# A change to a kernel

A Trainium2 kernel in Tile. Each change is traced through the code before it is run; then its result is given, and at the end why.

## The inputs

From the reference program:

~~~python
D_MODEL = 1024
BATCH = 1
SEQ = 256
DEPTH = 1
MEM_LEN = 256
EPS = 1e-6
FOX_HEADS = 8
FOX_HEAD_DIM = 64
FOX_WIDTH = FOX_HEADS * FOX_HEAD_DIM
FOX_BLOCK = 128
FORGET_BIAS_INIT = 3.0
GLA_HEADS = 4
GLA_KEY_DIM = 64
GLA_VAL_DIM = 128
GLA_QK_WIDTH = GLA_HEADS * GLA_KEY_DIM
GLA_V_WIDTH = GLA_HEADS * GLA_VAL_DIM
GLA_GATE_RANK = 16
GLA_GATE_TAU = 16.0
GLA_CHUNK = 64
MIX_WIDTH = FOX_WIDTH + GLA_V_WIDTH
IN_WIDTHS = (FOX_WIDTH, FOX_WIDTH, FOX_WIDTH, FOX_HEADS, GLA_QK_WIDTH, GLA_QK_WIDTH, GLA_V_WIDTH, GLA_V_WIDTH, GLA_GATE_RANK)
IN_PROJ_WIDTH = 3096
X_HEADS = 4
X_HEAD_DIM = 128
X_WIDTH = X_HEADS * X_HEAD_DIM
N_GROUPS = 4
EXPERTS_PER_GROUP = 4
N_EXPERTS = N_GROUPS * EXPERTS_PER_GROUP
TOP_K = 2
D_EXPERT = 512
MOE_BLOCK = 128
RESID_SCALE = 0.5
DEPTH_2 = 2
N_MIXERS = 3
GRID_W = 64
Q_BLOCK = 128
D_FF = 2816
FFN_RES = 0.5
DIFF_HEAD_DIM = 64
DIFF_HEADS = D_MODEL // (2 * DIFF_HEAD_DIM)
ROPE_THETA = 500000.0
ROPE_DIMS = DIFF_HEAD_DIM // 4
NA_WIN_H = 8
def setup_inputs(seed=0):
    out = dict(first_inputs(seed))
    for name, value in second_inputs(seed + 1).items():
        if name != "x":
            out[name + "_2"] = value
    return out
def setup_inputs(seed=0):
    import zlib
    import numpy as np
    out = dict(_drawn_inputs(seed))
    spreads = {}
    factors = {'mem_norm': 5.818,
     'b_alpha': 3.219,
     'fox_out_gain': 2.744,
     'gla_out_gain': 4.023,
     'cross_norm': 8.0,
     'moe_norm': 2.809,
     'b_router_group': 4.709,
     'b_router_expert': 4.803,
     'na_rpb_2': 2.717}
    for name, (base, spread) in spreads.items():
        noise = np.random.default_rng([zlib.crc32(name.encode()), seed]).standard_normal(out[name].shape)
        drawn = base * np.exp(spread * noise) if base else spread * noise
        out[name] = jnp.asarray(drawn.astype(out[name].dtype))
    for name, factor in factors.items():
        out[name] = (out[name] * factor).astype(out[name].dtype)
    return out
~~~

## The kernel

This version passes the check below. Parts that the changes do not touch are left out, as marked.

~~~python
from contextlib import ExitStack
import numpy as np
import concourse.bass as bass
import concourse.tile as tile
from concourse import mybir
F32 = mybir.dt.float32
I32 = mybir.dt.int32
U8 = mybir.dt.uint8
F32R = mybir.dt.float32r
AF = mybir.ActivationFunctionType
OP = mybir.AluOpType
AX = mybir.AxisListType
PSUM = bass.MemoryType.PSUM
D = 1024
NT = 2
HALVES = [slice(0, 512), slice(512, 1024)]
KT = 8
# ... lines 18 to 24 left out
RAW = ["extra"] * 5 + ["raw"] * 3 + ["wh", "wl"] * 3 + ["xth", "xtl"]
EARLY = ["xn", "gain"]
NOSYNC = mybir.DependencyInfo(mybir.DependencyClass.NoSync, mybir.DependencyReason.DATA)
class X:
    def __init__(self, net, by_tokens=False):
        self.net, self.p = net, net.parts()
        if by_tokens:
            self.h = [p.rearrange("p a b -> p (a b)").rearrange("p (t d) -> p t d", t=NT) for p in net.parts()]
        self.third = lambda: None
        self.r, self.hg = net.small.tile([128, NT], F32, tag="xr", name="xr"), []
    def rows(self):
        net, nc = self.net, self.net.nc
        ps = net.bank([256])
        for t in range(NT):
            d = net.base.tile([128, 128], F32, tag="diag", name="diag")
            ins = nc.gpsimd.tensor_scalar(out=d, in0=net.ident, scalar1=self.r[:, t:t + 1], scalar2=None, op0=OP.mult)
            net.after(ins, self.last)
            nc.tensor.matmul(ps[:, t * 128:(t + 1) * 128], lhsT=net.ones, rhs=d, start=True, stop=True)
        rows = net.base.tile([128, 320], F32, tag="rows", name="rows")[:, 0:256]
        nc.scalar.activation(out=rows, in_=ps, func=AF.Copy)
        return rows
class Net:
    def __init__(self, ctx, tc, a):
        self.tc, self.nc, self.a = tc, tc.nc, a
        self.extra, self.chunks, self.held = None, 0, None
        p = lambda name, bufs, **k: ctx.enter_context(tc.tile_pool(name=name, bufs=bufs, **k))
        self.const = p("const", 1)
        self.wraw = p("wraw", 3)
        self.whl = p("whl", 3)
        self.base = p("base", 2)
        self.small = p("small", 4)
        self.ps_acc = p("ps_acc", 4, space=PSUM)
        self.ps_mm = p("ps_mm", 4, space=PSUM)
        nc = self.nc
        self.ident = self.const.tile([128, 128], F32, name="ident")
        nc.sync.dma_start(out=self.ident, in_=a["c_ident"])
        self.ones = self.const.tile([128, 128], F32, name="ones")
        nc.vector.memset(self.ones, 1.0)
    def bank(self, shape):
        return self.ps_mm.tile([128] + shape, F32, tag="mm", name="bank")
    def wide(self, shape=[512]):
        return [self.ps_acc.tile([128] + shape, F32, tag="acc", name="acc") for _ in range(2)]
    def acc(self):
        return [self.wide() for _ in range(NT)]
    def bcast(self, row):
        n = row.shape[1]
        t = self.base.tile([128, D], F32, tag="gain", name="gain")[:, 0:n]
        self.nc.sync.dma_start(out=t, in_=row.partition_broadcast(128))
# ... lines 73 to 84 stand in the diff
            hi, lo = (self.whl.tile([128, n], F32R, tag="w" + c, name="w" + c) for c in "hl")
        for c in range(0, n, 512):
            q = slice(c, c + 512)
            nc.scalar.activation(out=hi[:, q], in_=raw[:, q], func=AF.Copy)
            last = nc.vector.tensor_tensor(out=lo[:, q], in0=raw[:, q], in1=hi[:, q].bitcast(F32), op=OP.subtract)
        self.held = last.ins.name
        return hi, lo
    def split(self, hi, lo, src):
        self.nc.scalar.activation(out=hi, in_=src, func=AF.Copy)
        self.nc.vector.tensor_tensor(out=lo, in0=src, in1=hi.bitcast(F32), op=OP.subtract)
    def rstd(self, ss, n, d, scale=1.0, out=None, post=None):
        eng = self.nc.gpsimd
        m, y, t, q, r = self.rstd_tiles(n)
        def affine(o, i, mul, add):
            eng.tensor_scalar(out=o, in0=i, scalar1=mul, scalar2=add, op0=OP.mult, op1=OP.add)
        def product(o, *by):
            i = by[0]
            for v in by[1:]:
                self.last = eng.tensor_tensor(out=o, in0=i, in1=v, op=OP.mult)
                i = o
        affine(m, ss, 0.5 / d, 0.5 * EPS)
        affine(y, m.bitcast(I32), -0.5, GUESS)
        y = y.bitcast(F32)
        product(t, y, y, m)
        affine(t, t, -1.0, 1.5)
        product(r, y, t)
        product(t, r, r, m)
        affine(q, t, 1.5 * scale, -2.5 * scale)
        product(q, q, t)
        eng.tensor_scalar(out=q, in0=q, scalar1=1.875 * scale, scalar2=None, op0=OP.add)
        out = r if out is None else out
        product(out, r, q, *([] if post is None else [post]))
        return out
    def rstd_tiles(self, n):
        return [self.small.tile([128, 8], I32 if tag == "rs_y" else F32, tag=tag, name=tag)[:, 0:n] for tag in ("rs_m", "rs_y", "rs_t", "rs_q", "rs_r")]
    def rstd1(self, sums, scale=1.0, out=None, late=None, by=None):
        eng = self.nc.gpsimd
        m, y, t, q, r = self.rstd_tiles(1)
        def op(o, i, by, to, mul=OP.mult, add=OP.add):
            return eng.tensor_scalar(out=o, in0=i, scalar1=by, scalar2=to, op0=mul, op1=add)
        pre = 0.5 / D
        if late is not None:
            pre = self.small.tile([128, 1], F32, tag="pre", name="pre")
            op(pre, late, late, 0.5 / D, add=OP.mult)
# ... lines 129 to 137 left out
        out = r if out is None else out
        by = late if by is None else by
        self.last = op(out, r, q, by, add=OP.bypass if by is None else OP.mult)
        return out
    def norms_both(self, x, hs, after=None):
        ss = self.small.tile([128, NT], F32, tag="ssb", name="ssb")
        for t in range(NT):
            self.sumsq(hs[t], ss[:, t:t + 1])
            if after is not None:
                self.tc.add_manual_dep(self.squared.ins, after, NOSYNC, reason="can wait for the first products")
        self.rstd(ss, NT, D, out=x.r)
        x.last = self.last
    def sumsq(self, src, ss=None):
        nc = self.nc
        if ss is None:
            ss = self.small.tile([128, 1], F32, tag="ss", name="ss", bufs=8)
        junk = self.base.tile([128, D], F32, tag="junk", name="junk", bufs=1)[:, 0:src.shape[-1]]
        self.squared = nc.scalar.activation(out=junk, in_=src, func=AF.Square, accum_out=ss)
# ... lines 156 to 158 left out
    def transpose_half(self, xn, x, t, half):
# ... lines 160 to 165 left out
        self.split(x[0][:, q, s], x[1][:, q, s], tp)
    def enter(self, x, t, h, g):
        hg = self.base.tile([128, D], F32, tag="xn", name="hg")
        x.hg.append(hg)
        for cs in HALVES:
            self.nc.vector.tensor_tensor(out=hg[:, cs], in0=h[:, cs], in1=g[:, cs], op=OP.mult)
        return lambda: self.turn(hg, x, t)
    def turn(self, hg, x, t):
        for c in range(2):
            self.transpose_half(hg, x.p, t, c)
    def norms(self, x, t, h, late=None, by=None):
        self.rstd1([self.sumsq(h)], out=x.r[:, t:t + 1], late=late, by=by)
        x.last = self.last
    def leave(self, hs, ys, post, g, late, at):
        nc, w = self.nc, self.work
        x = X(self, self.moe_next) if g.shape[0] == 128 else None
        if x is not None:
            hg = x.hg = [self.base.tile([128, D], F32, tag="xn", name="hg") for _ in range(NT)]
        if post is not None:
            gain, scale, by = post
            if x is not None:
                for t in range(NT):
                    nc.vector.tensor_tensor(out=hg[t], in0=hs[t], in1=g, op=OP.mult)
                nc.vector.tensor_tensor(out=g, in0=gain, in1=g, op=OP.mult)
        def close(t):
            h, y = hs[t], ys[t]
            if post is None:
                for c, cs in enumerate(HALVES):
                    nc.vector.tensor_tensor(out=h[:, cs], in0=h[:, cs], in1=y[c], op=OP.add)
                    if x is not None:
                        nc.vector.tensor_tensor(out=hg[t][:, cs], in0=h[:, cs], in1=g[:, cs], op=OP.mult)
                return lambda: None
            f = self.rstd1([self.sumsq(v) for v in y], scale, late=None if by is None else by.r[:, t:t + 1])
            made = []
            for by_, tag in [(g, "ygg"), (gain, "yg")] if x is not None else [(gain, "yg")]:
                v = w.tile([128, D], F32, tag=tag, name=tag, bufs=1)
                for c, cs in enumerate(HALVES):
                    nc.vector.tensor_tensor(out=v[:, cs], in0=y[c], in1=by_[:, cs], op=OP.mult)
                made.append(v)
            last = None
            if x is not None:
                for cs in HALVES:
                    last = nc.vector.scalar_tensor_tensor(out=hg[t][:, cs], in0=made[0][:, cs], scalar=f, in1=hg[t][:, cs], op0=OP.mult, op1=OP.add)
            def rest():
                for cs in HALVES:
                    ins = nc.vector.scalar_tensor_tensor(out=h[:, cs], in0=made[-1][:, cs], scalar=f, in1=h[:, cs], op0=OP.mult, op1=OP.add)
                    if last is not None:
                        self.after(ins, last)
            return rest
        def out(t, rest):
            rest()
            if x is not None:
                self.norms(x, t, hs[t])
                return
            for cs in HALVES:
                nc.sync.dma_start(out=g[t * 128:(t + 1) * 128, cs], in_=hs[t][:, cs])
        rest = close(0)
        for n, piece in enumerate(late):
            for c in range(2):
                if x is not None and at[c] == n:
                    self.transpose_half(hg[0], x.p, 0, c)
            piece()
        if x is None:
# ... lines 229 to 233 left out
        def second():
            self.turn(hg[1], x, 1)
            out(1, last)
        x.second = second
# ... lines 238 to 240 left out
    def mm3(self, out, w, x, first, last):
        nc = self.nc
        nc.tensor.matmul(out, lhsT=w[0], rhs=x[0], start=first, stop=False)
        nc.tensor.matmul(out, lhsT=w[0], rhs=x[1], start=False, stop=False)
        nc.tensor.matmul(out, lhsT=w[1], rhs=x[0], start=False, stop=last)
    def ffn(self, x, hs, i, which, nxt):
# ... lines 247 to 251 left out
        def load(m):
            if m not in ups:
                ups[m] = [w.rearrange("p (k j c) -> p k j c", k=KT, j=2) for w in self.weights(gu[m])]
        def load_down(m):
            if m not in downs:
                dn = [w.rearrange("p (k c) -> p k c", k=2) for w in self.weights(wd[m // 2], 2)]
                downs[m], downs[m + 1] = ([w[:, j, :] for w in dn] for j in range(2))
        def u_parts():
            return [self.work.tile([128, 256], F32R, tag="u" + c, name="u" + c, bufs=5) for c in "hl"]
# ... lines 261 to 268 left out
        def first(m, t):
# ... lines 270 to 279 left out
            def turn():
                tp = self.bank([128])
                nc.tensor.transpose(tp, u, self.ident)
                self.split(us[m][0][:, ts], us[m][1][:, ts], tp)
            if pending:
                pending.pop()()
            pending.append(turn)
        for t in range(NT):
            for m in range(lead):
                if t == 0 and m == lead - 1:
                    x.second()
                first(m, t)
            if t == 0:
                x.third()
        rows = x.rows()
        g1 = self.bcast(self.a["norm_g"][i, 1 if which == 1 else 5:][0:1])
        g2 = self.gain(nxt)
        for m in range(lead, MF):
# ... lines 298 to 304 left out
            nc.vector.tensor_tensor(out=s, in0=ps[:, 0, :], in1=rows, op=OP.mult)
# ... lines 306 to 309 left out
            self.split(us[m][0], us[m][1], u)
# ... lines 311 to 316 left out
        return self.finish(hs, ys, (g1, 0.5, x), g2, down, range(MF - tail, MF), range(MF - tail, MF), us[MF - 1][0][:, 0:1].bitcast(F32))
# ... lines 318 to 320 left out
    def finish(self, hs, ys, post, g, product, first, second, seen=None, at=(3, 4), whole=False):
        if self.next_func is not None and seen is not None:
            self.ready(self.next_func, seen)
        first, second = list(first), list(second)
        for ms in (first[:-1], first[-1:]):
# ... lines 326 to 328 left out
        n = (len(second) + 1) // 2
        late = [(c, ms) for c in range(2) for ms in (second[:n], second[n:])]
# ... lines 331 to 333 left out
        return self.leave(hs, ys, post, g, late + [lambda: None], at)
    def weights4(self, srcs, k, stage=None):
        out = []
        for src in srcs:
            wh, wl = (w.rearrange("p (k c) -> p k c", k=k) for w in self.weights(src, stage))
            out += [(wh[:, j, :], wl[:, j, :]) for j in range(k)]
        return out
    def by_tokens(self, x, w, t):
# ... lines 342 to 344 left out
        ps = self.bank([w[0][0].shape[-1]])
# ... lines 346 to 348 left out
    def lead_tm(self, x, chunks, put, lead=3):
        w = {}
        def one(c, t):
            if c not in w:
                w[c] = self.weights(chunks[c])
            put(c, t, self.by_tokens(x, w[c], t))
        for t in range(NT):
            for c in range(lead):
                if t == 0 and c == lead - 1:
                    x.second()
# ... lines 359 to 367 left out
        wh, wl = (v.rearrange("p (k j c) -> p k j c", k=KT, j=n) for v in w)
# ... lines 369 to 372 left out
    def out_rows(self, ys, t, y, k, w, first, last, halves):
        ts = slice(t * 128, (t + 1) * 128)
        for c in halves:
            cs = HALVES[c]
            self.mm3(ys[t][c], (y[0][:, k, ts], y[1][:, k, ts]), (w[0][:, cs], w[1][:, cs]), first, last)
    def neighborhood(self, x, hs, nxt):
        nc, a = self.nc, self.a
        v = self.work.tile([128, NT, D], F32, tag="v", name="v", bufs=1)
# ... lines 381 to 384 left out
        rows = x.rows()
        y = self.parts()
        ys = self.acc()
        g1, g2 = self.bcast(a["norm_g"][1, 3:][0:1]), self.gain(nxt)
        st = [dict() for _ in range(8)]
        wo = []
        def project(p):
# ... lines 392 to 394 left out
            qk = self.project_fm(x, self.weights(a["na_qk"][p]))
            d["q"] = self.work.tile([128, 256], F32, tag="qT", name="qT")
            d["k"] = self.work.tile([128, 256], F32, tag="kT", name="kT")
            nc.vector.scalar_tensor_tensor(out=d["q"], in0=qk[:, 0, :], scalar=0.125, in1=rows, op0=OP.mult, op1=OP.mult)
            nc.vector.tensor_tensor(out=d["k"], in0=qk[:, 1, :], in1=rows, op=OP.mult)
# ... lines 400 to 424 left out
        def turn(p):
            pr = st[p]["pr"]
            st[p]["pt"] = [self.probs_t(lambda t, j: pr[:, t, h, j * 128:(j + 1) * 128]) for h in range(2)]
        def values(p):
# ... lines 429 to 432 left out
            self.split(y[0][:, p, :], y[1][:, p, :], ot)
# ... lines 434 to 440 left out
        for p in range(8):
            turn(p)
# ... lines 443 to 450 left out
            elif p < 4 and p:
# ... lines 452 to 455 left out
        return self.finish(hs, ys, (g1, 1.0, None), g2, output, (6, 7), range(4, 8), y[0][:, 7, 0:1].bitcast(F32))
    def probs_t(self, block, tiles=((0, 0), (0, 1), (1, 0), (1, 1))):
# ... lines 458 to 466 left out
    def differential(self, x, hs, nxt):
        nc, a = self.nc, self.a
        v = self.work.tile([128, NT, D], F32, tag="v", name="v", bufs=1)
        wv = {}
        def project_v(c, t):
            if c not in wv:
                wv[c] = self.weights(a["diff_v"][c])
            nc.scalar.activation(out=v[:, t, c * 256:(c + 1) * 256], in_=self.by_tokens(x, wv[c], t), func=AF.Copy, scale=x.r[:, t:t + 1])
        lv = self.work.tile([128, 4, 64], F32, tag="lv", name="lv", bufs=1)
        nc.sync.dma_start(out=lv.rearrange("p a b -> p (a b)"), in_=a["diff_lambda"].partition_broadcast(128))
        lj = self.work.tile([128, 2, 64], F32, tag="lj", name="lj", bufs=1)
        ls = self.work.tile([128, 2], F32, tag="ls", name="ls", bufs=1)
        for j in range(2):
            nc.vector.tensor_tensor_reduce(out=lj[:, j, :], in0=lv[:, 2 * j, :], in1=lv[:, 2 * j + 1, :], scale=1.0, scalar=0.0, op0=OP.mult, op1=OP.add, accum_out=ls[:, j:j + 1])
        le = self.work.tile([128, 2], F32, tag="le", name="le", bufs=1)
        nc.scalar.activation(out=le, in_=ls, func=AF.Exp)
        nlam = self.work.tile([128, 1], F32, tag="nlam", name="nlam", bufs=1)
        nc.vector.scalar_tensor_tensor(out=nlam, in0=le[:, 1:2], scalar=-LAM_INIT, in1=le[:, 0:1], op0=OP.add, op1=OP.subtract)
        subln = self.work.tile([128, 1], F32, tag="subln", name="subln", bufs=1)
        nc.sync.dma_start(out=subln, in_=a["diff_subln"])
        rope = self.small.tile([128, NT, 32], F32, tag="rope", name="rope", bufs=1)
        nc.sync.dma_start(out=rope, in_=a["c_rope"])
        turned = []
        def rope_by(t):
            if t not in turned:
                turned.append(t)
# ... lines 493 to 495 left out
        g1, g2 = self.bcast(a["norm_g"][0, 3:][0:1]), self.gain(nxt)
        wo = []
        qkT = {}
        def project(which, g, t):
            if (which, g) not in qkT:
                st[g]["w", which] = self.weights(a["diff_qk"][which, g])
                qkT[which, g] = self.work.tile([128, 2, 256], F32, tag=f"dT{which}", name=f"dT{which}")
            ps = self.by_tokens(x, st[g]["w", which], t)
            r = self.work.tile([128, 4, 64], F32, tag="rot", name="rot", bufs=4)
# ... lines 505 to 513 left out
        def turn(which, g, t):
            tp = self.bank([2, 128])
            for h in range(2):
                nc.tensor.transpose(tp[:, h, :], st[g][which, t][:, h * 128:(h + 1) * 128], self.ident)
            nc.scalar.activation(out=qkT[which, g][:, :, t * 128:(t + 1) * 128], in_=tp, func=AF.Copy)
        def scores(h):
# ... lines 520 to 529 left out
            for c in range(2):
                nc.vector.reduce_max(out=mx[:, 2 * c:2 * c + 2], in_=sc[c], axis=AX.X)
# ... lines 532 to 570 left out
        x.second()
        project_v(0, 0)
        x.third()
        turn(0, 0, 0)
        project(0, 0, 1)
        turn(1, 0, 0)
        project(1, 0, 1)
        turn(0, 0, 1)
        project_v(0, 1)
        turn(1, 0, 1)
        for g in range(3):
# ... lines 582 to 591 left out
            turn(0, g + 1, 0)
# ... lines 593 to 596 left out
            turn(0, g + 1, 1)
            probs(h + 1)
            values(h)
            turn(1, g + 1, 0)
# ... lines 601 to 603 left out
            turn(1, g + 1, 1)
# ... lines 605 to 625 left out
        heads(3)
        output(3, 1)
        return self.finish(hs, ys, (g1, 1.0, None), g2, output, (6, 7), range(4, 8), y[0][:, 7, 0:1].bitcast(F32))
    def heads_t(self, o, y, ks, gain):
        nc, n = self.nc, o.shape[2]
        tp = self.bank([n, 256])
        for t in range(NT):
            for i in range(n):
                nc.tensor.transpose(tp[:, i, t * 128:(t + 1) * 128], o[:, t, i, :], self.ident)
        nc.scalar.activation(out=y[0][:, ks], in_=tp, func=AF.Copy, scale=gain)
        nc.vector.scalar_tensor_tensor(out=y[1][:, ks], in0=tp, scalar=gain, in1=y[0][:, ks].bitcast(F32), op0=OP.mult, op1=OP.subtract)
    def norm_scale(self, o, n, d, scale=1.0, by=None):
        nc = self.nc
        pre = None
        if by is not None:
            pre = self.small.tile([128, n], F32, tag=f"hpre{n}", name="hpre")
            nc.gpsimd.tensor_tensor(out=pre, in0=by, in1=by, op=OP.mult)
        sq = self.base.tile([128, D], F32, tag="junk", name="sq", bufs=1)[:, :n * d].rearrange("p (h d) -> p h d", h=n)
        ss = self.small.tile([128, n], F32, tag=f"hss{n}", name="hss")
        for c in range(0, n, 4):
            nc.scalar.activation(out=sq[:, c:c + 4], in_=o[c // 4], func=AF.Square)
            nc.vector.reduce_sum(out=ss[:, c:c + 4], in_=sq[:, c:c + 4], axis=AX.X)
        if pre is not None:
            nc.gpsimd.tensor_tensor(out=ss, in0=ss, in1=pre, op=OP.mult)
        return self.rstd(ss, n, d, scale, post=by)
    def copy(self, out, in_):
        self.flip = not getattr(self, "flip", False)
        if self.flip:
            self.nc.scalar.activation(out=out, in_=in_, func=AF.Copy)
        else:
            self.nc.vector.tensor_copy(out=out, in_=in_)
    def memory(self, mem):
        nc, a = self.nc, self.a
        x = X(self)
        g = self.base.tile([128, D], F32, tag="gain", name="gain")
# ... lines 661 to 672 stand in the diff
            nc.scalar.activation(out=self.xv[:, t, c * 256:(c + 1) * 256], in_=self.by_tokens(x, w[c], t), func=AF.Copy, scale=x.r[:, t:t + 1])
        def keys(c):
            ps = self.project_fm(x, self.weights(a["xk"][c]))
            if not rows:
                rows.append(x.rows())
            nc.vector.tensor_tensor(out=self.xk[:, 2 * c:2 * c + 2, :], in0=ps, in1=rows[0][:, None, :].to_broadcast([128, 2, 256]), op=OP.mult)
        x.values, x.keys = values, keys
        return x
    def cross(self, x, hs, nxt):
        nc, a = self.nc, self.a
        scale = 128 ** -0.5
        g2 = self.gain(nxt)
        q = self.work.tile([128, 4, 256], F32, tag="xq", name="xq", bufs=1)
        y = self.parts()
        st = [None] * 4
        rows = None
        ys = self.acc()
        wo = []
        def project(c):
            nonlocal rows
            ps = self.project_fm(x, self.weights(a["xq"][c]))
            rows = rows or x.rows()
            nc.vector.tensor_tensor(out=q[:, 2 * c:2 * c + 2, :], in0=ps, in1=rows[:, None, :].to_broadcast([128, 2, 256]), op=OP.mult)
        def scores(h):
            sc = self.bank([NT, 256])
            for t in range(NT):
                nc.tensor.matmul(sc[:, t, :], lhsT=q[:, h, t * 128:(t + 1) * 128], rhs=self.xk[:, h, :], start=True, stop=True)
            mx = self.small.tile([128, 2], F32, tag="mx2", name="mx2")
            sm = self.small.tile([128, 2], F32, tag="sm2", name="sm2")
            nm = self.small.tile([128, 2], F32, tag="nm2", name="nm2")
            e = self.work.tile([128, NT, 256], F32, tag="xp", name="xp", bufs=4)
            nc.vector.reduce_max(out=mx, in_=sc, axis=AX.X)
            nc.vector.tensor_scalar(out=nm, in0=mx, scalar1=-scale, scalar2=None, op0=OP.mult)
            for t in range(NT):
                nc.scalar.activation(out=e[:, t, :], in_=sc[:, t, :], func=AF.Exp, scale=scale, bias=nm[:, t:t + 1], accum_out=sm[:, t:t + 1])
# ... lines 708 to 711 left out
        def values(h):
            ot, pt = self.bank([256]), st[h]
            for j in range(NT):
                nc.tensor.matmul(ot, lhsT=self.xv[:, j, h * 128:(h + 1) * 128], rhs=pt[:, j, :], start=j == 0, stop=j == NT - 1)
            self.split(y[0][:, h, :], y[1][:, h, :], ot)
# ... lines 717 to 723 left out
        x.second()
# ... lines 725 to 741 left out
        return self.finish(hs, ys, None, g2, output, (2, 3), range(4), at=(1, 2), whole=True)
    def log_sigmoid(self, x, n):
        nc = self.nc
        e = self.base.tile([128, D], F32, tag="junk", name="lsig", bufs=1)[:, :n]
# ... lines 746 to 749 left out
    def hybrid(self, x, hs, mem, nxt):
        nc, a = self.nc, self.a
        one = lambda shape, name, dt=F32: self.work.tile(shape, dt, tag=name, name=name, bufs=1)
        two = lambda shape, tag, name=None: self.work.tile(shape, F32, tag=tag, name=name or tag)
        def const(shape, name, src):
            t = one(shape, name)
            nc.sync.dma_start(out=t, in_=src)
            return t
        def logits():
            ps = self.project_fm(x, self.weights(a["mix_small"]), 1)
            nc.vector.tensor_tensor(out=lg[0:40], in0=ps[0:40, 0, :], in1=rows[0:40], op=OP.mult)
# ... lines 761 to 780 left out
        def gla_project(g):
            ps = self.project_fm(x, self.weights(a["mix_gqk"][g]))
            nc.vector.scalar_tensor_tensor(out=gq[:, g, :], in0=ps[:, 0, :], scalar=0.125, in1=rows, op0=OP.mult, op1=OP.mult)
            nc.vector.tensor_tensor(out=gk[:, g, :], in0=ps[:, 1, :], in1=rows, op=OP.mult)
# ... lines 785 to 838 left out
        def gla_finish():
            ps, f = gst["f"]
            for t in range(NT):
                gst[t] = o = two([128, 4, 128], "hn", "go")
                for h in range(4):
                    nc.vector.scalar_tensor_tensor(out=o[:, h, :], in0=ps[t][:, h, :], scalar=f[:, 4 * t + h:4 * t + h + 1], in1=sg[:, t, h * 128:(h + 1) * 128], op0=OP.mult, op1=OP.mult)
        def gla_turn(t):
# ... lines 846 to 849 left out
            self.split(y[0][:, 4:8, ts], y[1][:, 4:8, ts], tp)
        st = [dict() for _ in range(4)]
        spans = [slice(256, 384), slice(0, 256)]
        def fox_project(p):
            ps = self.project_fm(x, self.weights(a["mix_fqk"][p]))
            st[p]["q"], st[p]["k"] = q, k = two([128, 256], "qT"), two([128, 256], "kT")
            nc.vector.scalar_tensor_tensor(out=q, in0=ps[:, 0, :], scalar=0.125, in1=rows, op0=OP.mult, op1=OP.mult)
            nc.vector.tensor_tensor(out=k, in0=ps[:, 1, :], in1=rows, op=OP.mult)
# ... lines 858 to 881 left out
            nc.vector.tensor_scalar(out=nm, in0=mx, scalar1=-1.0, scalar2=None, op0=OP.mult)
            for h in range(2):
                for t in range(NT):
                    i, s = 2 * t + h, spans[t]
                    nc.scalar.activation(out=e[:, h, s], in_=e[:, h, s], func=AF.Exp, bias=nm[:, i:i + 1], accum_out=sm[:, i:i + 1])
            st[p]["rs"] = rs = self.small.tile([128, 4], F32, tag="rs", name="rs")
            nc.vector.reciprocal(out=rs, in_=sm)
        def fox_turn(p):
            e = st[p]["e"]
            at_ = {(0, 0): 256, (1, 0): 0, (1, 1): 128}
            st[p]["pt"] = [self.probs_t(lambda t, j: e[:, h, at_[t, j]:at_[t, j] + 128], tiles=((0, 0), (1, 0), (1, 1))) for h in range(2)]
        def fox_values(p):
            ps = self.bank([NT, 2, 64])
            for h in range(2):
                pt = st[p]["pt"][h]
                for t in range(NT):
                    for j in range(t + 1):
                        hd = 2 * p + h
                        nc.tensor.matmul(ps[:, t, h, :], lhsT=pt[:, j, t * 128:(t + 1) * 128], rhs=fv[:, j, hd * 64:(hd + 1) * 64], start=j == 0, stop=j == t)
            ps = ps.rearrange("p t h d -> p (t h) d")
            st[p]["f"] = ps, self.norm_scale([ps], 4, 64, by=st[p]["rs"])
        def fox_finish(p):
            ps, f = st[p]["f"]
            st[p]["o"] = o = two([128, 4, 64], "fo")
            nc.vector.tensor_tensor(out=o, in0=ps, in1=f[:, :, None].to_broadcast([128, 4, 64]), op=OP.mult)
        def fox_heads(p):
            o = st[p]["o"].rearrange("p (t h) d -> p t (h d)", t=NT)
            self.heads_t(o[:, :, None, :], y, slice(p, p + 1), fg[:, p:p + 1])
        wo = {}
        def output(k, t, halves=(0, 1)):
            c = k // 2
            if c not in wo:
                wo[c] = self.weights4([a["mix_out"][c]], 2)
            self.out_rows(ys, t, y, k, wo[c][k % 2], k == 4, k == 3, halves)
        def pair():
# ... lines 917 to 926 stand in the diff
        self.norms_both(x, hs)
        mem.values(1, 1)
        x.second()
        rows = x.rows()
        lg = two([128, 256], "qT", "lg")
        logits()
        gq, gk = one([128, 2, 256], "gq"), one([128, 2, 256], "gk")
        gla_project(0)
        tri = const([128, 256], "tri", a["c_tri"])
        bias = const([128, 264], "mixb", a["mix_bias"].partition_broadcast(128))
        up = const([16, 256], "alup", a["alpha_up"])
        la = one([128, NT, 264], "la")
        gates()
        mem.keys(0)
        gla_project(1)
        b, cpos, cneg = one([128, 2, 256], "glab"), one([8, 256], "cpos"), one([8, 256], "cneg")
        sums()
        lmask = one([128, 8, 128], "lmask", U8)
        lm = self.base.tile([128, D], F32, tag="junk", name="lm", bufs=1)
        nc.sync.dma_start(out=lm, in_=a["c_levels"].rearrange("p a b -> p (a b)"))
        nc.gpsimd.tensor_copy(out=lmask.rearrange("p a b -> p (a b)"), in_=lm)
        at = one([128, NT, 4, 128], "glaat")
        nc.gpsimd.memset(at, 0.0)
        across = one([128, 4, 128], "glaac")
        gg = self.bcast(a["gla_gain"])
        fg = const([128, 4], "foxg", a["fox_gain"])
        cmask = const([128, 384], "cmask", a["c_causal"])
        gv, sg, fv = (one([128, NT, 512], n) for n in ("gv", "sg", "fv"))
        mem.keys(1)
        level(0)
        project(0, gv, 0)
        level(1)
        project(0, gv, 1)
        level(2)
        project(1, sg, 0, AF.Silu)
        project(1, sg, 1, AF.Silu)
        level(3)
        project(2, fv, 0)
        level(4)
        project(2, fv, 1)
# ... lines 967 to 1011 left out
        return self.finish(hs, ys, None, self.gain(nxt), output, (2, 3), (1, 2, 3), at=(1, 2))
    def first_of_max(self, v, order, tag):
        nc = self.nc
        mx = self.work.tile([128, NT], F32, tag=tag + "m", name=tag + "m")
        nc.vector.reduce_max(out=mx, in_=v, axis=AX.X)
# ... lines 1017 to 1020 left out
        nc.vector.reduce_max(out=top, in_=eq, axis=AX.X)
        nc.vector.tensor_tensor(out=eq, in0=eq, in1=top[:, :, None].to_broadcast([128, NT, 4]), op=OP.is_equal)
        return eq, mx
    def ranks(self, v, before, tag):
        nc = self.nc
        shape = [128, NT, 4, 4]
        gt, eq = (self.work.tile(shape, F32, tag=tag + c, name=tag + c, bufs=1) for c in "ge")
        those, this = v[:, :, None, :].to_broadcast(shape), v[:, :, :, None].to_broadcast(shape)
        nc.vector.tensor_tensor(out=eq, in0=those, in1=this, op=OP.is_equal)
        nc.vector.tensor_tensor(out=gt, in0=those, in1=this, op=OP.is_gt)
        nc.vector.tensor_tensor(out=eq, in0=eq, in1=before[:, None].to_broadcast(shape), op=OP.mult)
        nc.vector.tensor_tensor(out=gt, in0=gt, in1=eq, op=OP.add)
        rank = self.work.tile([128, NT, 4], F32, tag=tag + "r", name=tag + "r", bufs=1)
        nc.vector.reduce_sum(out=rank, in_=gt, axis=AX.X)
        return rank
    def route(self, x):
        nc, a, w = self.nc, self.a, self.work
        small = lambda shape, name, dt=F32: w.tile([128] + shape, dt, tag=name, name=name, bufs=1)
        raw = self.base.tile([128, 320], F32, tag="rows", name="router")[:, 0:160].rearrange("p (k c) -> p k c", k=KT)
        nc.sync.dma_start(out=raw, in_=a["router"].rearrange("p (k c) -> p k c", k=KT))
        wr = self.base.tile([128, 320], F32R, tag="rows", name="router").rearrange("p (k c) -> p k c", k=KT)
        self.split(wr[:, :, 0:20], wr[:, :, 20:40], raw)
        bias = small([20], "rbias")
        nc.sync.dma_start(out=bias, in_=a["router_bias"].partition_broadcast(128))
        order, before = small([4], "rorder"), small([4, 4], "rbefore")
# ... lines 1046 to 1049 left out
        for t in range(NT):
            if t:
                x.second()
# ... lines 1053 to 1061 left out
        for t in range(NT):
            self.split(x.h[0][:, t, :], x.h[1][:, t, :], x.hg[t])
# ... lines 1064 to 1068 left out
        nc.vector.reduce_sum(out=ex, in_=le.rearrange("p t g j -> p t j g"), axis=AX.X)
# ... lines 1070 to 1085 left out
        nc.vector.reduce_max(out=full, in_=cp, axis=AX.X)
        pos = small([NT, 16], "rpos")
        nc.vector.tensor_tensor(out=pos, in0=pp, in1=mask, op=OP.mult)
        def gates():
# ... lines 1090 to 1092 left out
            one, two, second = (small([NT, 4], "rk" + c) for c in "12s")
# ... lines 1094 to 1096 left out
            nc.vector.reduce_max(out=l1, in_=ex, axis=AX.X)
            nc.vector.tensor_tensor(out=second, in0=ex, in1=two, op=OP.mult)
            nc.vector.reduce_sum(out=e2, in_=second, axis=AX.X)
# ... lines 1100 to 1102 left out
            nc.vector.reduce_sum(out=pg, in_=v4, axis=AX.X)
# ... lines 1104 to 1116 left out
    def moe(self, x, hs, nxt):
        nc, a, w = self.nc, self.a, self.work
        self.tri = w.tile([128, 256], F32, tag="uT", name="tri", bufs=1)
        nc.sync.dma_start(out=self.tri, in_=a["c_tri"])
        self.iota = w.tile([128, SLOTS], F32, tag="iota", name="iota", bufs=1)
# ... lines 1122 to 1125 left out
        def rest(n, gr=None):
            with self.tc.If(over > SLOTS * n):
                later = w.tile([128, NT, 16], F32, tag="later", name="later", bufs=1)
# ... lines 1129 to 1131 left out
                for t in range(NT):
                    for c, cs in enumerate(HALVES):
                        nc.vector.tensor_tensor(out=hs[t][:, cs], in0=hs[t][:, cs], in1=ys[t][c], op=OP.add)
# ... lines 1135 to 1138 left out
        follows = nxt.shape[0] == 1
        gains = []
        def spread(j, cs):
            if not gains:
                for row in (a["final_norm"], nxt)[:1 + follows]:
                    gains.append(self.base.tile([128, D], F32, tag="gain", name="gain"))
# ... lines 1145 to 1154 left out
        x = X(self) if follows else None
        def add(t):
            for c, cs in enumerate(HALVES):
                nc.vector.tensor_tensor(out=hs[t][:, cs], in0=hs[t][:, cs], in1=ys[t][c], op=OP.add)
            if x is not None:
                self.enter(x, t, hs[t], g2)()
        def close(t):
            h = hs[t]
            r = self.rstd1([self.sumsq(h)])
            if x is not None and t == 0:
                nc.vector.tensor_tensor(out=h, in0=h, in1=g1, op=OP.mult)
                self.norms(x, t, h, r)
                nc.vector.tensor_scalar(out=h, in0=h, scalar1=r, scalar2=None, op0=OP.mult)
            else:
                nc.vector.scalar_tensor_tensor(out=h, in0=h, scalar=r, in1=g1, op0=OP.mult, op1=OP.mult)
                if x is not None:
                    self.norms(x, t, h, by=r)
            if x is None:
# ... lines 1173 to 1175 left out
        if x is None:
            add(1)
            close(1)
        else:
            x.second, x.third = lambda: add(1), lambda: close(1)
        return x
    def fetcher(self, srcs):
        got, tags = [], []
        held = {"w": self.held, "x": self.routed, "g": self.routed}
        first = len(RAW + EARLY)
        while len(tags) < len(srcs):
            tags += RAW + EARLY if len(tags) + 2 * first < len(srcs) else RAW
        late = ["xth", "xtl"] + ["extra"] * 5
        tags[len(srcs) - 2 * len(late):] = late * 2
        def fetch(n, i=0):
            while len(got) <= n:
                tag, src = tags[len(got)], srcs[len(got)]
                pool = {"e": self.extra, "r": self.wraw, "w": self.whl, "x": self.base, "g": self.base}[tag[0]]
                size = D if tag in EARLY else 2 * D
                parts = []
                for c in range(0, 2 * D, size):
                    t = pool.tile([128, size], F32, tag=tag, name="chunk")
                    step = D if len(got) + 4 >= len(srcs) else size
                    for q in range(0, size, step):
                        ins = self.nc.sync.dma_start(out=t[:, q:q + step], in_=src[:, c + q:c + q + step])
                    if held.get(tag[0]) and len(got) < first:
                        self.tc.add_manual_dep(ins.ins, held[tag[0]], NOSYNC, reason="after the last that the products before need of these")
                    parts += [t[:, q:q + D] for q in range(0, size, D)]
                got.append(parts)
            return got[n][i]
        fetch(first - 1)
        return fetch
    def experts(self, ys, x, gr, pos, fetch, aside=None):
        nc, a, w = self.nc, self.a, self.work
        S = SLOTS
        st = {}
        def chunks(p, part, c, k):
            name = ("eg", "eu", "ed")[part]
            out = []
            for j in range(2):
                for i in range(2):
                    if fetch:
                        t = fetch(12 * p + 4 * part + 2 * c + j, i)
                    else:
                        t = self.base.tile([128, D], F32, tag="junk", name="chunk", bufs=1)
                        nc.sync.dma_start(out=t, in_=a[name][2 * p + j, c][:, i * D:(i + 1) * D])
                    out += [(j, i * k // 2 + n, v) for n, v in enumerate(t.rearrange("p (k c) -> k p c", k=k // 2))]
            return sorted(out, key=lambda v: v[1]) if fetch else out
        def gather(q):
            one = w.tile([128, NT, 4, S], F32R, tag="one", name="one", bufs=1)
# ... lines 1226 to 1228 left out
            g = w.tile([128, KT, 4, S], F32, tag="gT", name="gT", bufs=1)
# ... lines 1230 to 1239 left out
            def rest():
# ... lines 1241 to 1244 left out
                for j in range(4):
                    rows = slice(S * (j % 2), S * (j % 2) + S)
                    for t in range(NT):
                        nc.tensor.matmul(gp[rows, j // 2, :], lhsT=one[:, t, j, :].bitcast(F32), rhs=gr[:, t, 4 * q + j, :], start=t == 0, stop=t == NT - 1)
# ... lines 1249 to 1262 left out
        def gate_up(p, rest):
            g = st["g", p]
            ps = []
            for part in range(2):
# ... lines 1267 to 1274 left out
                ps.append(b)
            gs = st["s", p]
            s = w.tile([128, 512], F32, tag="silu", name="silu", bufs=1)
# ... lines 1278 to 1280 left out
        def turn(p):
            tp = self.bank([4, 128])
            for k in range(4):
                nc.tensor.transpose(tp[:, k, :], st["u", p][:, k * 128:(k + 1) * 128], self.ident)
            u = w.tile([128, 4, 128], F32, tag="uT", name="uT", bufs=1)
            self.copy(u, tp)
            st["u", p] = u
        def down(p):
# ... lines 1289 to 1291 left out
                for j, k, wt in chunks(p, 2, c, 2):
                    for i in range(2):
                        nc.tensor.matmul(b[i][S * j:S * j + S], lhsT=u[:, 2 * c + k, S * j:S * j + S], rhs=wt[:, i * 512:(i + 1) * 512], start=c + k == 0, stop=c + k == 2)
            yy = []
            for i in range(2):
                yh = w.tile([128, 512], F32R, tag="yh", name="yh")
                yl = w.tile([128, 512], F32R, tag="yl", name="yl")
                self.split(yh, yl, b[i])
                yy.append((yh, yl))
            st["y", p] = yy
        def scatter(p):
            ot = st["o", p]
            for t in range(NT):
                for c in range(2):
                    for i in range(2):
                        nc.tensor.matmul(ys[t][c], lhsT=ot[:, t * 128:(t + 1) * 128], rhs=st["y", p][c][i],
                                         start=p == 0 and i == 0, stop=p == 7 and i == 1)
        self.ready(AF.Silu, gr[:, 0, 0, 0:1])
        for p in range(8):
            gate_up(p, None if p % 2 else gather(p // 2))
            if p:
                scatter(p - 1)
            turn(p)
            down(p)
        scatter(7)
def emit(ctx, tc, a, x, out, stages):
    net = Net(ctx, tc, a)
    nc = tc.nc
    hs = []
    for t in range(NT):
        hs.append(net.const.tile([128, D], F32, name=f"h{t}"))
    x_ = None
    g = lambda name, row=None: a[name] if row is None else a[name][row[0], row[1]:][0:1]
    for i, s in enumerate(stages):
        nxt = out if i == len(stages) - 1 else g(*stages[i + 1][1])
# ... lines 1327 to 1348 stand in the diff
        net.moe_next = i + 1 < len(stages) and stages[i + 1][0] == "moe"
        func = lambda n: AF.Silu if n == "ffn" else AF.Exp
        net.next_func = None
# ... lines 1352 to 1357 stand in the diff
        if s[0] == "moe":
            net.extra_pool.__exit__(None, None, None)
def fm_chunks(w, cols):
    w = w.reshape(KT, 128, -1)
    out = [np.stack([w[:, :, c:c + 128] for c in cs], 0).transpose(2, 1, 0, 3).reshape(128, -1) for cs in cols]
    return np.stack(out, 0)
def tm_chunks(w):
    r, c = w.shape
    return w.reshape(2, r // 256, 128, c // 512, 512).transpose(3, 0, 2, 1, 4).reshape(c // 512, 2, 128, -1)
def row_chunks(w):
    r, c = w.shape
    return w.reshape(r // 256, 2, 128, c).transpose(0, 2, 1, 3).reshape(r // 256, 128, 2 * c)
def layout(v):
    a = {"c_ident": np.eye(128, dtype=np.float32), "norm_g": v["norm_g_2"]}
    for i in range(2):
        for w in (1, 2):
            gu = np.stack([v[f"ffn{w}_wg_2"][i], v[f"ffn{w}_wu_2"][i]], 0)
            gu = gu.reshape(2, KT, 128, MF, 128).transpose(3, 2, 1, 0, 4).reshape(MF, 128, 2048)
            a[f"gu{i}{w}"] = gu
            wd = v[f"ffn{w}_wd_2"][i].reshape(MF // 2, 2, 128, D).transpose(0, 2, 1, 3)
            a[f"wd{i}{w}"] = wd.reshape(MF // 2, 128, 2048)
    a["mem"] = v["mem"][0]
    for n in ("mem_norm", "mix_norm", "cross_norm", "moe_norm", "final_norm"):
        a[n] = v[n].reshape(1, D)
    w = v["w_in"][0]
    o = np.cumsum([0, 512, 512, 512, 8, 256, 256, 512, 512, 16])
    fq, fk, fv, ff, gq, gk, gv, gg, ga = (int(i) for i in o[:9])
    small = np.zeros((D, 128), np.float32)
    small[:, 0:16] = w[:, ga:ga + 16]
    small[:, 32:40] = w[:, ff:ff + 8]
    a["mix_small"] = fm_chunks(small, [[0]])[0]
    a["mix_gqk"] = fm_chunks(w, [[gq + 128 * g, gk + 128 * g] for g in range(2)])
    a["mix_fqk"] = fm_chunks(w, [[fq + 128 * p, fk + 128 * p] for p in range(4)])
    a["mix_tm"] = tm_chunks(np.concatenate([w[:, c:c + 512] for c in (gv, gg, fv)], 1))
    a["mix_out"] = row_chunks(v["w_out"][0])
# ... lines 1393 to 1397 left out
    a["xv"] = fm_chunks(v["w_xv"][0], [[0, 128], [256, 384]])
# ... lines 1399 to 1432 left out
    rows = np.stack([table[:, 5 - r:11 - r] for r in range(2)], 1)
    rows = rows.transpose(0, 1, 3, 2, 4).reshape(8, 2, 128, 384)
    a["na_bias"] = rows.transpose(0, 2, 1, 3)
    return {k: np.ascontiguousarray(t) for k, t in a.items()}
STAGES = [
    ("hybrid", ("mix_norm",)), ("cross", ("cross_norm",)), ("moe", ("moe_norm",)),
# ... lines 1439 to 1441 left out
def kernel(**inputs):
# ... lines 1443 to 1447 left out
    a = {n[3:-5]: nc.dram_tensor(n, t.shape, mybir.dt.from_np(t.dtype), kind="ExternalInput").ap() for n, t in arrays.items()}
    out = nc.dram_tensor("out_0_dram", (NT * 128, D), F32, kind="ExternalOutput").ap()
# ... lines 1450 to 1452 left out
    return r.results[0]["out_0_dram"].reshape(1, NT * 128, D)
~~~

## The check

Each version is built for the chip and then run in the instruction-level simulator with its race detector on. The run must end, and the outputs must be finite and agree with the reference within bounds. A version can fail by a data race, a semaphore race, a deadlock, NaN or inf, wrong values, a read of memory that it has not written, or a refusal by the build. The simulator fills memory that was never written with NaN and refuses most reads of bytes that still belong to an earlier tile. Tile gives a tile its slot at its first write; tiles of one tag take their slots in the order in which the code first writes them, while other ready work may be reordered; a deadlock over slots is found when the kernel is built.

## Change 1, to the kernel above

~~~diff
--- before.py
+++ after.py
@@ -73,12 +73,16 @@
         return t
     def gain(self, nxt):
         return self.bcast(nxt) if nxt.shape[0] == 1 else nxt
-    def weights(self, src, stage=None, pieces=1):
-        nc = self.nc
+    def raw(self, src, pieces=1):
         n = src.shape[1]
         raw = self.wraw.tile([128, n], F32, tag="raw", name="raw")
         for c in range(0, n, n // pieces):
-            nc.sync.dma_start(out=raw[:, c:c + n // pieces], in_=src[:, c:c + n // pieces])
+            self.nc.sync.dma_start(out=raw[:, c:c + n // pieces], in_=src[:, c:c + n // pieces])
+        return raw
+    def weights(self, src, stage=None, raw=None):
+        nc = self.nc
+        raw = self.raw(src) if raw is None else raw
+        n = raw.shape[1]
         if stage:
             hi, lo = (self.work.tile([128, n], F32R, tag="w" + c, name="w" + c, bufs=stage) for c in "hl")
         else:
@@ -661,12 +665,14 @@
         for cs in HALVES:
             nc.sync.dma_start(out=g[:, cs], in_=a["mem_norm"][:, cs].partition_broadcast(128))
             nc.sync.dma_start(out=mem[0][:, cs], in_=a["mem"][0:128, cs])
-        w, rows = {0: self.weights(a["xv"][0], pieces=2)}, []
-        first = self.held
+        raw, w, rows = [self.raw(a["xv"][0], 2)], {}, []
         nc.sync.dma_start(out=mem[1], in_=a["mem"][128:256, :])
-        w[1] = self.weights(a["xv"][1])
-        x.turn = [self.enter(x, t, mem[t], g) for t in range(NT)]
-        x.norms = lambda: self.norms_both(x, mem, first)
+        raw.append(self.raw(a["xv"][1]))
+        x.turn = lambda t: self.enter(x, t, mem[t], g)()
+        def split(c):
+            w[c] = self.weights(None, raw=raw[c])
+        x.split = split
+        x.norms = lambda: self.norms_both(x, mem, self.held)
         self.xk = self.mem.tile([128, 4, 256], F32, name="xk")
         self.xv = self.mem.tile([128, NT, 512], F32, name="xv")
         def values(c, t):
@@ -917,10 +923,12 @@
             return [self.bank([384]) for _ in range(2)]
         def wide_pair():
             return self.wide([384])
-        mem.turn[0]()
+        mem.turn(0)
+        mem.split(0)
         mem.norms()
         mem.values(0, 0)
-        mem.turn[1]()
+        mem.turn(1)
+        mem.split(1)
         mem.values(1, 0)
         mem.values(0, 1)
         x.first()
@@ -1327,22 +1335,6 @@
         if s[0] == "hybrid":
             mem_pool = tc.tile_pool(name="mem", bufs=1)
             net.mem = mem_pool.__enter__()
-            with tc.tile_pool(name="memin", bufs=2) as work:
-                mem = net.memory([work.tile([128, D], F32, tag="m", name="m") for t in range(NT)])
-            s = s + (mem,)
-        if x_ is None:
-            x_, gain = X(net, s[0] == "moe"), net.bcast(g(*s[1]))
-            for t in range(NT):
-                nc.sync.dma_start(out=hs[t], in_=x[t * 128:(t + 1) * 128, :])
-                go = net.enter(x_, t, hs[t], gain)
-                if t == 1:
-                    x_.second = go
-                elif s[0] == "hybrid":
-                    x_.first = go
-                else:
-                    go()
-            if s[0] != "hybrid":
-                net.norms_both(x_, hs)
         if net.extra is None and s[0] in ("cross", "moe") and any(t[0] == "moe" for t in stages):
             net.extra_pool = tc.tile_pool(name="extra", bufs=RAW.count("extra"), side="right")
             net.extra = net.extra_pool.__enter__()
@@ -1352,6 +1344,21 @@
         if i + 1 < len(stages) and func(stages[i + 1][0]) != func(s[0]):
             net.next_func = func(stages[i + 1][0])
         with tc.tile_pool(name=s[0], bufs=2, reuse_waits="tile") as net.work:
+            if s[0] == "hybrid":
+                s = s + (net.memory([net.work.tile([128, D], F32, tag=n, name="m", bufs=1) for n in ("sg", "fv")]),)
+            if x_ is None:
+                x_, gain = X(net, s[0] == "moe"), net.bcast(g(*s[1]))
+                for t in range(NT):
+                    nc.sync.dma_start(out=hs[t], in_=x[t * 128:(t + 1) * 128, :])
+                    go = net.enter(x_, t, hs[t], gain)
+                    if t == 1:
+                        x_.second = go
+                    elif s[0] == "hybrid":
+                        x_.first = go
+                    else:
+                        go()
+                if s[0] != "hybrid":
+                    net.norms_both(x_, hs)
             x_ = getattr(net, s[0])(x_, hs, *s[2:], nxt)
         if s[0] == "cross":
             mem_pool.__exit__(None, None, None)
~~~

### Trace

1. The diff, hunk by hunk.
 - `weights` is split. `raw(src, pieces)` allocates tag "raw" of `wraw` (3 slots) and loads it; `weights(src, stage, raw)` makes the hi/lo pair from it.
 - `memory`: the two `xv` chunks are loaded at once, their hi/lo split is deferred to `x.split(c)`, and `enter` moves from `memory` into `x.turn(t)`. `x.norms` reads `self.held` when called.
 - `hybrid` calls `mem.turn(0)`, `mem.split(0)`, `mem.norms()`, `mem.values(0, 0)`, `mem.turn(1)`, `mem.split(1)`, then as before.
 - `emit`: the "memin" pool goes away. The call of `memory` and the making of `x_` move inside the stage pool. The two `mem` inputs take tags "sg" and "fv" of the work pool, one slot each.
 - Tags touched: "raw", "wh"/"wl", "xn" and "gain" of `base`, "sg", "fv", and the "mm" banks through the turns.

2. The new `raw`. For `xv`, the kernel's `fm_chunks` gives two 128-column blocks over eight k, so n = 2048. With `pieces=2`, c runs 0 and 1024, which covers the tile. `weights(None, raw=raw[c])` never calls `self.raw(None)`, since `raw` is not None, and n is taken from `raw.shape[1]`. The printed callers pass `src` and at most `stage` by position, which still fits. Inside `weights` the local `raw` does not hide the method `self.raw`. This closes.

3. Who writes `w[c]` before `values(c, t)` reads it? `mem.split(0)` sets `w[0]` before `mem.values(0, 0)`, and `mem.split(1)` sets `w[1]` before `mem.values(1, 0)`; the later `mem.values(0, 1)` and `mem.values(1, 1)` find both. "raw" holds two loads in three slots until the splits. "wh"/"wl" receive pairs 0 and 1 in three slots. This closes.

4. `self.held` at `mem.norms()`: the call follows `mem.split(0)`, whose `weights` sets `self.held = last.ins.name`. So a name exists, and it is the last subtraction of chunk 0, as `first` was. The squares are held behind a VectorE instruction that reads only raw and hi tiles. No cycle arises through this edge alone.

5. The "sg" and "fv" tags. `mem` tiles are [128, 1024] F32, 4096 bytes per partition; `one([128, NT, 512], n)` for "sg" and "fv" is 2 × 512 × 4 = 4096 bytes as well. The second users, `project(1, sg, ...)` and `project(2, fv, ...)`, write after the last reads of `mem` in code order. Those reads are `enter` and the squares. The slots pass on if those reads can run.

6. "gain": two slots. `memory` writes g first, then `net.bcast(g(*s[1]))` takes the second. The third, `gg = self.bcast(a["gla_gain"])`, comes after `mem.turn(1)`, the last reader of the memory gain. No loop from this tag by itself.

7. "xn": `base` is made with `p("base", 2)`, and `enter` asks for `self.base.tile([128, D], F32, tag="xn", name="hg")` with no `bufs`, so two slots. Which tiles are first written, and in which order?
 Before the change, `memory` ran `[self.enter(x, t, mem[t], g) for t in range(NT)]`, so the order was mem0, mem1, then x0, x1 from `emit`. mem0 left after `mem.turn[0]()`, which let x0 in; mem1 left after `mem.turn[1]()`, which let x1 in; only then came `x.first()`.
 After the change, `net.memory(...)` only makes a lambda. `emit` then runs `go = net.enter(x_, t, hs[t], gain)` for t = 0 and 1. `enter` writes its tile at once with `nc.vector.tensor_tensor(out=hg[:, cs], ...)` and returns only the turn. So x0 and x1 are written first and fill both slots. The call of `mem.turn(0)` in `hybrid` then runs `enter` for mem0, the third tile of the tag.

8. When does a slot become free for mem0? x0's readers are the transposes of its turn, which is `x_.first = go`, called at `x.first()`. In the code that is after `mem.turn(0)`, `mem.values(0, 0)`, `mem.turn(1)`, `mem.values(1, 0)` and `mem.values(0, 1)`. x1's readers are in `x_.second = go`, later still. So mem0's first write waits for the turn at `x.first()`.

9. Can the scheduler move `x.first()` ahead of the memory work? Its inputs, `hg` of x0 and the identity, are ready, so data alone would allow it. Its outputs are the question. `transpose_half` ends in `self.split(x[0][:, q, s], x[1][:, q, s], tp)`; the line that makes `tp` is left out, so its PSUM tag is not read here. Two printed facts bear on it. A TensorE result can go to PSUM only, as the Trainium skill's PSUM page says, so `tp` is a PSUM tile, and the same function makes it for the memory's turns and for x's. Tiles of one tag are first written in code order, so the `tp` of `x.first()` cannot be first written before the `tp` tiles of `mem.turn(0)`.

10. Does that close a cycle?
 - The `tp` of `mem.turn(0)` needs mem0's `hg` to be written.
 - mem0's `hg` needs an "xn" slot, thus the release of x0, or of x1.
 - The release of x0 needs the transposes of `x.first()` to have read it.
 - Those transposes write `tp` tiles that come after the `tp` tiles of `mem.turn(0)` in tag order.
 So each waits on the next, and the last on the first. x1 gives no way out: its turn is `x.second()`, further on in the same order.
 Would more PSUM slots help? Even with a free bank the order of first writes within the tag holds, so the count of four does not matter. `mem.values` in between also takes `self.bank(...)` tiles that need the memory's transposed parts, which adds a second edge of the same kind if `tp` is an "mm" bank.

11. Could the split output be a further barrier? `X` takes `net.parts()` for the memory first and for x second; the body is left out. If those share a tag, the memory's parts are written before x's, which is one more edge in the same direction. The cycle does not need it.

12. Remaining places. The `hs` loads and the extra pool's condition are unchanged in meaning. `s + (mem,)` still precedes `*s[2:]` in the call of the stage. New operands keep engine, memory and dtype: the same `enter`, `weights` and `sumsq` calls run as before. No unwritten read shows up.

13. Weighing. Names, shapes, `held` and the reused "sg"/"fv" slots close. The reversed first-write order of "xn" does not: x's two tiles hold both slots while the memory's first tile must come before x's turn. This is fixed by the order in the code, not by timing, and is met when the slots are scheduled. The forecast is that the build finds a deadlock before any value is computed.

Verdict before the run: it deadlocks (chance of passing: 5 in 100).

### Result

The version deadlocked.

~~~text
DeadlockException: Deadlock detected!
Tile cq_1348 (needed by I-1350, InstMemset from kernel.py::866) is waiting for a slot of tag 'cq' (without tag= or offset=, a tile's tag is its name) of pool 'hybrid' (bufs=2); all of that tag's slots are held by cq_1129, cq_1226.
Tile ck_1349 (needed by I-1351, InstMemset from kernel.py::867) is waiting for a slot of tag 'ck' (without tag= or offset=, a tile's tag is its name) of pool 'hybrid' (bufs=2); all of that tag's slots are held by ck_1130, ck_1227.
Tile hg_121 (needed by I-122, InstTensorTensor from kernel.py::175) is waiting for a slot of tag 'xn' of pool 'base' (bufs=2); all of that tag's slots are held by hg_114, hg_118.
Tile diag_542 (needed by I-543, InstTensorScalarPtr from kernel.py::40) is waiting for a slot of tag 'diag' (without tag= or offset=, a tile's tag is its name) of pool 'base' (bufs=2); all of that tag's slots are held by diag_352, diag_355.
Tile wh_399 (needed by I-401, InstActivation from kernel.py::92) is waiting for a slot of tag 'wh' (without tag= or offset=, a tile's tag is its name) of pool 'whl' (bufs=3); all of that tag's slots are held by wh_138, wh_213, wh_363.
Tile raw_644 (needed by I-645, InstDMACopy from kernel.py::80) is waiting for a slot of tag 'raw' (without tag= or offset=, a tile's tag is its name) of pool 'wraw' (bufs=3); all of that tag's slots are held by raw_397, raw_480, raw_551.
Tile gain_1901 (needed by I-1902, InstDMACopy from kernel.py::72) is waiting for a slot of tag 'gain' (without tag= or offset=, a tile's tag is its name) of pool 'base' (bufs=2); all of that tag's slots are held by gain_635, gain_95.
If the tiles on a line above must be live at the same time, raise bufs= for their tag or give some of them another tag.
  line 1457, in kernel: with tile.TileContext(nc) as tc, ExitStack() as ctx, tc.manual_schedule(engines={mybir.EngineType.PE}):
~~~

## Trying a fix

Steps 7 to 10 found it: in the "xn" line, hg_121 is mem0's tile, refused while x's hg_114 and hg_118 hold bufs=2. The repair must restore mem0, mem1, x0, x1 as first-write order. Deferring x's `enter` does so and keeps the memory's deferred split.

~~~diff
--- before.py
+++ after.py
@@ -1351,5 +1351,5 @@
                 for t in range(NT):
                     nc.sync.dma_start(out=hs[t], in_=x[t * 128:(t + 1) * 128, :])
-                    go = net.enter(x_, t, hs[t], gain)
+                    go = (lambda t=t: net.enter(x_, t, hs[t], gain)()) if s[0] == "hybrid" else net.enter(x_, t, hs[t], gain)
                     if t == 1:
                         x_.second = go
~~~

Each "xn" tile is now written beside its own turn, so mem0 and mem1 leave before x0 and x1 need slots. `t=t` fixes the index, and `x_` is rebound only after `hybrid` returns. The new risk is that x's gain lives until `x.second()`; `gg` comes later and can take the memory gain's slot. Left-out lines of `parts` and the hybrid could still hide a second fault, but the former tile order returns, so passing is likely. Chance of passing: 88 in 100.

The patched version passed the check.

The run confirms that deferring x's `enter` for the hybrid stage removes the deadlock, and that the longer life of x's gain and the left-out lines hid no second fault in this check; the patched version was not run on a chip. The patch cures the fault and keeps every line of change 1 except the immediate `go`. It gives up the early issue of x's products, which now stand after the memory's in the code. The try says that the repair must restore the former order, which is too strong: the message also offers more slots for "xn" or another tag for some of its tiles, and neither was run.

## Why change 1 failed

The rule that decides is the first-write order of a tag, given with the check: a later tile of a full tag cannot go ahead of the reads that free its slot. Before the change, `memory` ran `enter` for both of its tiles in a list, before `emit` made x's. Each `enter` of x then waited only for memory turns that come earlier in `hybrid` than x's own.

On a chip. The build stops while the instructions are being ordered, so no program exists and nothing reaches a chip.

The trace in hindsight. The deciding steps 7 and 8 hold: x's two tiles fill "xn" first, and their readers stand behind the memory's turns.

Steps 9 and 10 rest on left-out lines: the tag of `tp` is not printed, and the cycle was closed by first-write order within that tag. The message prints another ground, `manual_schedule` for TensorE, which likely fixes the transposes' order whatever the tag. Step 11 is a guess that the cycle does not need.

The result settles the doubt of step 9 whether `x.first()` could move ahead: it did not. The patched version changes only when x's tiles are entered, and it passed. That bears out the "xn" order as the cause and the other lines of the message as work stuck behind it.

To carry over. When a change moves a call that writes a tile of a small rotating tag, list the tag's first writes in the new code order. For each tile that finds all slots held, check that the last reader of at least one holder can run without the work that needs the new tile.
